# A change to a kernel

A Trainium2 kernel in raw Bass. Each change is traced through the code before it is run; then its result is given, and at the end why.

## The inputs

From the reference program:

~~~python
D_MODEL = 1024
BATCH = 1
SEQ = 1024
DEPTH = 1
HEAD_DIM = 64
SWA_Q_HEADS = 8
SWA_KV_HEADS = 2
SWA_WINDOW = 128
DIL_HEADS = 4
DIL_PAIRS = ((128, 1), (512, 4), (2048, 16))
MEM_HEADS = 4
MEM_LEN = 256
BLOCK = 128
ROPE_THETA = 10000.0
LN_EPS = 1e-5
RMS_EPS = 1e-6
DEEPNORM_ALPHA = (2 * DEPTH) ** 0.25
DEEPNORM_BETA = (8 * DEPTH) ** -0.25
W_A = SWA_Q_HEADS * HEAD_DIM
W_KV_A = SWA_KV_HEADS * HEAD_DIM
W_B = DIL_HEADS * HEAD_DIM
W_C = MEM_HEADS * HEAD_DIM
D_MIX = W_A + W_B + W_C
IN_SPLITS = (W_A, W_KV_A, W_KV_A, W_B, W_B, W_B, W_C, D_MIX)
D_IN = sum(IN_SPLITS)
kernel_name = "hymba_swa_sink_dilated_mem_deepnorm"
_drawn_inputs = setup_inputs
def setup_inputs(seed: int = 0) -> dict:
    key = jax.random.key(seed)
    ks = jax.random.split(key, 10)
    x = jax.random.normal(ks[0], (BATCH, SEQ, D_MODEL), jnp.float32)
    mem = jax.random.normal(ks[1], (BATCH, MEM_LEN, D_MODEL), jnp.float32)
    w_in = jax.random.normal(ks[2], (DEPTH, D_MODEL, D_IN), jnp.float32) * D_MODEL ** -0.5
    b_in = 0.02 * jax.random.normal(ks[3], (DEPTH, D_IN), jnp.float32)
    w_mem = jax.random.normal(ks[4], (DEPTH, D_MODEL, 2 * W_C), jnp.float32) * D_MODEL ** -0.5
    attn_sinks = 0.5 * jax.random.normal(ks[5], (DEPTH, SWA_Q_HEADS), jnp.float32)
    g_branch = 1.0 + 0.05 * jax.random.normal(ks[6], (DEPTH, D_MIX), jnp.float32)
    w_out = (jax.random.normal(ks[7], (DEPTH, D_MIX, D_MODEL), jnp.float32)
             * D_MIX ** -0.5 * DEEPNORM_BETA)
    ln_gain = 1.0 + 0.05 * jax.random.normal(ks[8], (DEPTH, D_MODEL), jnp.float32)
    ln_bias = 0.02 * jax.random.normal(ks[9], (DEPTH, D_MODEL), jnp.float32)
    return {"x": x, "mem": mem, "w_in": w_in, "b_in": b_in, "w_mem": w_mem,
            "attn_sinks": attn_sinks, "g_branch": g_branch, "w_out": w_out,
            "ln_gain": ln_gain, "ln_bias": ln_bias}
def setup_inputs(seed=0):
    import zlib
    import numpy as np
    out = dict(_drawn_inputs(seed))
    spreads = {}
    factors = {'attn_sinks': 8.0, 'g_branch': 3.866, 'ln_bias': 2.858}
    for name, (base, spread) in spreads.items():
        noise = np.random.default_rng([zlib.crc32(name.encode()), seed]).standard_normal(out[name].shape)
        drawn = base * np.exp(spread * noise) if base else spread * noise
        out[name] = __import__('jax').numpy.asarray(drawn.astype(out[name].dtype))
    for name, factor in factors.items():
        out[name] = (out[name] * factor).astype(out[name].dtype)
    return out
~~~

## The kernel

This version passes the check below. Parts that the changes do not touch are left out, as marked.

~~~python
from contextlib import ExitStack
import numpy as np
import concourse.bass as bass
from concourse import mybir
F32 = mybir.dt.float32
F32R = mybir.dt.float32r
ALU = mybir.AluOpType
ACT = mybir.ActivationFunctionType
AX = mybir.AxisListType
P = 128
SEQ = 1024
DM = 1024
MEM = 256
NB = SEQ // P
NBM = MEM // P
KT = DM // P
HD = 64
HA, GA = 8, 2
# ... lines 19 to 22 left out
DEPTH = 1
ALPHA = float((2 * DEPTH) ** 0.25)
# ... lines 25 to 28 left out
C = 256
HALF = 512
W_A, W_KV, W_B, W_C = HA * HD, GA * HD, HB * HD, HC * HD
# ... lines 32 to 37 left out
FT = (W_A + W_B + W_C) // P
# ... lines 39 to 43 left out
def units():
# ... lines 45 to 48 left out
        b = [("b", i, j, 1, i + 1) for j in range(HB)]
        c = [("c", i, 2 * j, 2, NBM) for j in range(HC // 2)]
        out += [a[0], b[0], a[1], b[1], a[2], b[2], a[3], b[3], c[0], c[1]]
# ... lines 52 to 66 stand in the diff
        return [(0, C * (heads - 1) + nk * P)]
    return [(c, min(c + HALF, nk * P)) for c in range(0, nk * P, HALF)]
def prob_tiles(u):
    kind, i, _, heads, nk = UNITS[u]
    if kind == "b":
        return [(0, t, t * P) for t in range(nk)]
    first = i + 1 - nk if kind == "a" else 0
    return [(hh, first + t, hh * C + t * P) for hh in range(heads) for t in range(nk)]
class Plan:
    def __init__(self):
# ... lines 77 to 81 left out
        self.key_jobs = [n for n, (c, _) in enumerate(self.jobs)
                         if self.chunks[c][0] in ("mk", "kva", "kb")]
        self.steps = [("rows", 0), ("rows", 1), ("rows", 2)]
        for n in range(len(self.jobs)):
# ... lines 86 to 88 left out
            if n - 1 in self.key_jobs:
                self.steps.append(("keys", self.key_jobs.index(n - 1)))
        wide, narrow = [], []
        for what, n in self.steps:
            if what == "rows":
# ... lines 94 to 100 stand in the diff
            if v < len(UNITS):
                narrow.append(("q", v))
            if 0 <= v - 1 < len(UNITS):
                wide += [("scores", v - 1, c) for c in range(len(key_chunks(v - 1)))]
            if 0 <= v - 2 < len(UNITS):
                for c in range(-(-len(prob_tiles(v - 2)) // 4)):
# ... lines 107 to 118 stand in the diff
          ident_d, rope_d, mask_a_d, mask_b_d, out):
    plan = Plan()
    jobs, kinds = plan.jobs, plan.chunks
    n_jobs, n_units = len(jobs), len(UNITS)
    with ExitStack() as ctx:
        def sem(name):
# ... lines 125 to 150 stand in the diff
        top = -(-nc.sbuf_base // 32) * 32
        def at(name, shape, dt, offset):
            return nc.alloc_sbuf_tensor_at(name, shape, dt, offset=offset)
        class Region:
            def __init__(self, size):
# ... lines 156 to 162 left out
        x_hi = at("x_hi", [P, KT, SEQ], F32R, r_x.base)
        x_lo = at("x_lo", [P, KT, SEQ], F32R, lo_half)
        wo_hi = at("wo_hi", [P, FT, DM], F32R, r_x.base)
        wo_raw = at("wo_raw", [P, FT, DM], F32, lo_half)
        wo_lo = at("wo_lo", [P, FT, DM], F32R, lo_half)
# ... lines 168 to 180 left out
        zt = at("zt", [P, FT, SEQ], F32, r_z.base)
# ... lines 182 to 187 left out
        gate = [r_s.base + s * 2 * nbytes(KT, P) for s in range(2)]
        g_hi = [at(f"g_hi{s}", [P, KT, P], F32R, o) for s, o in enumerate(gate)]
        g_raw = [at(f"g_raw{s}", [P, KT, P], F32, o + nbytes(KT, P)) for s, o in enumerate(gate)]
        g_lo = [at(f"g_lo{s}", [P, KT, P], F32R, o + nbytes(KT, P)) for s, o in enumerate(gate)]
        gain = at("gain", [P, DM], F32, r_s.base)
        bias = at("bias", [P, DM], F32, r_s.base + nbytes(DM))
        res = [at(f"res{s}", [P, DM], F32, r_s.base + (2 + s) * nbytes(DM)) for s in range(2)]
# ... lines 195 to 209 left out
        gate_e = [at(f"gate_e{s}", [P, HALF], F32, Region(nbytes(HALF)).base) for s in range(2)]
# ... lines 211 to 217 left out
        z_bias, neg_z_bias = small("z_bias", FT), small("neg_z_bias", FT)
        g_col = small("g_col", FT)
# ... lines 220 to 226 left out
        square_out = at("square_out", [P, DM], mybir.dt.bfloat16, Region(2 * DM).base)
        stats, moments = small("stats", 2, 2, 6), small("moments", 2, 2)
        ln_log, ln_rstd, ln_shift = small("ln_log", 2), small("ln_rstd", 2), small("ln_shift", 2)
# ... lines 230 to 237 stand in the diff
            n = turns[key]
            return n, ring[n % len(ring)]
        def slot_of(c):
            return (c + 2) % 3
        def heads_view(ap, n):
            return ap.rearrange("p (h d) -> p h d", h=n)
# ... lines 244 to 247 left out
        def v_tile(u, t, hh):
            kind, _, h0, _, _ = UNITS[u]
# ... lines 250 to 254 left out
        def q_cols(u, hh):
            kind, _, h0, _, _ = UNITS[u]
# ... lines 257 to 268 left out
        block = ctx.enter_context(nc.Block())
        @block.sync
        def _(sp):
            def load_rows(r):
# ... lines 273 to 276 left out
                sp.dma_start(rows[r % 2][:, :], src).then_inc(rows_in[r % 2], 16)
            def load_chunk(c):
                if c >= 3:
                    sp.wait_ge(wide_full, plan.wide["job", plan.last_job[c - 3]] + 1)
                _, of_mem, col, _ = kinds[c]
                src = (w_mem if of_mem else w_in)[0, :, col:col + C]
                src = src.rearrange("(k p) n -> p k n", p=P)
                for h in range(2):
                    k = slice(h * KT // 2, (h + 1) * KT // 2)
                    sp.dma_start(w_raw[slot_of(c)][:, k, :], src[:, k, :])\
                      .then_inc(chunk_in[slot_of(c)][h], 16)
            def load_gate(f):
# ... lines 289 to 295 stand in the diff
            load_rows(0)
            sp.dma_start(ident[:, :], ident_d).then_inc(ident_in, 16)
# ... lines 298 to 303 left out
            sp.dma_start(b_row[:, :], b_in[0, 0:QKV].partition_broadcast(P)).then_inc(bias_in, 16)
            load_rows(4)
            sp.dma_start(rope[:, :, :], rope_d.rearrange("(b p) d -> p b d", p=P)).then_inc(rope_in, 16)
# ... lines 307 to 311 left out
            with nc.allow_non_contiguous_dma(reason="one value per partition"):
                sp.dma_start(z_bias[:, :], b_in[0, COL_Z:].rearrange("(f p) -> p f", p=P))\
                  .then_inc(gate_cols_in, 16)
                sp.dma_start(g_col[:, :], g_branch[0].rearrange("(f p) -> p f", p=P))\
                  .then_inc(gate_cols_in, 16)
            sp.dma_start(sink_row[:, :], sinks[0].partition_broadcast(P)).then_inc(sinks_in, 16)
            sp.dma_start(mask_a[:, :], mask_a_d).then_inc(masks_in, 16)
            sp.dma_start(mask_b[:, :], mask_b_d).then_inc(masks_in, 16)
            for c in range(4, len(kinds)):
# ... lines 321 to 328 stand in the diff
                if i >= 2:
                    sp.wait_ge(stored[i % 2], 16 * (i // 2))
                sp.dma_start(res[i % 2][:, :], x[0, i * P:(i + 1) * P, :]).then_inc(res_in[i % 2], 16)
            load_residual(0)
            load_residual(1)
            for i in range(NB):
                sp.wait_ge(finished, i + 1)
                sp.dma_start(out[0, i * P:(i + 1) * P, :], res[i % 2][:, :]).then_inc(stored[i % 2], 16)
                if i + 2 < NB:
                    load_residual(i + 2)
            for s in range(2):
# ... lines 340 to 352 stand in the diff
                    n, bank = bank_of(narrow, plan.narrow, ("rows", r, h))
                    if n >= 2:
                        pe.wait_ge(narrow_read[n % 2], n // 2)
# ... lines 356 to 359 left out
            def project(n):
# ... lines 361 to 363 left out
                pe.wait_ge(narrow_read[split % 2], split // 2 + 1)
                _, bank = bank_of(wide, plan.wide, ("job", n))
# ... lines 366 to 368 left out
                cols = slice(i * P, (i + 1) * P)
                for h in range(2):
                    pe.wait_ge(chunk_rounded, 2 * c + h + 1)
                    pe.wait_ge(chunk_split, 2 * c + h + 1)
                    for k in range(h * KT // 2, (h + 1) * KT // 2):
                        dst = bank[:, 0:C]
                        pe.matmul(dst, t_hi[:, k, cols], w_hi[s][:, k, :], start=(k == 0), stop=False)
                        pe.matmul(dst, t_hi[:, k, cols], w_lo[s][:, k, :], start=False, stop=False)
                        mm = pe.matmul(dst, t_lo[:, k, cols], w_hi[s][:, k, :], start=False, stop=(k == KT - 1))
                mm.then_inc(wide_full, 1)
            def transpose_keys(k):
                _, heads = key_dst(k)
                if k < NBM:
                    pe.wait_ge(h_read, plan.key_jobs[k] + 1)
# ... lines 383 to 385 left out
                if n >= 2:
                    pe.wait_ge(narrow_read[n % 2], n // 2)
                for h in range(heads):
                    twice = keys2[k % 2][:, h, :, :].rearrange("p a d -> p (a d)")
                    t = pe.transpose(bank[:, h * P:(h + 1) * P], twice, ident[:, :])
                t.then_inc(narrow_full, 1)
# ... lines 392 to 411 stand in the diff
                if n >= 2:
                    pe.wait_ge(narrow_read[n % 2], n // 2)
                pe.wait_ge(q_twice, u + 1)
                for hh in range(heads):
                    twice = q2[u % 2][:, hh, :, :].rearrange("p a d -> p (a d)")
                    t = pe.transpose(bank[:, hh * P:(hh + 1) * P], twice, ident[:, :])
                t.then_inc(narrow_full, 1)
            def score(u):
# ... lines 420 to 432 stand in the diff
                            dst = bank[:, hh * C:hh * C + nk * P]
                            keys = k_a[:, h // (HA // GA), (i + 1 - nk) * P:(i + 1) * P]
                        elif kind == "b":
                            dst, keys = bank[:, 0:hi - lo], k_b[:, h, lo:hi]
                        else:
                            dst, keys = bank[:, hh * C:(hh + 1) * C], k_c[:, h, :]
                        pe.matmul(dst, q_hi[u % 2][:, hh * P:(hh + 1) * P], keys, start=True, stop=False)
                        mm = pe.matmul(dst, q_lo[u % 2][:, hh * P:(hh + 1) * P], keys, start=False, stop=True)
                    mm.then_inc(wide_full, 1)
            def transpose_probs(u):
                pe.wait_ge(probs_ready, u + 1)
                tiles = prob_tiles(u)
                for c, _ in plan.pt_chunks(u):
                    n, bank = bank_of(narrow, plan.narrow, ("probs", u, c))
                    if n >= 2:
                        pe.wait_ge(narrow_read[n % 2], n // 2)
                    for j, (_, _, col) in enumerate(tiles[4 * c:4 * c + 4]):
                        t = pe.transpose(bank[:, j * P:(j + 1) * P], prob[u % 2][:, col:col + P], ident[:, :])
                    t.then_inc(narrow_full, 1)
            def times_v(u):
                heads = UNITS[u][3]
# ... lines 454 to 467 stand in the diff
            def transpose_y(i):
                pe.wait_ge(o_scaled, i + 1)
                for h in range(2):
                    n, bank = bank_of(narrow, plan.narrow, ("y", i, h))
                    if n >= 2:
                        pe.wait_ge(narrow_read[n % 2], n // 2)
                    for j in range(4):
# ... lines 475 to 514 stand in the diff
            def chunk_hi(c):
                s = slot_of(c)
                for h in range(2):
                    act.wait_ge(chunk_in[s][h], 16 * (c // 3 + 1))
                    k = slice(h * KT // 2, (h + 1) * KT // 2)
                    act.activation(w_hi[s][:, k, :], w_raw[s][:, k, :], ACT.Copy).then_inc(chunk_rounded, 1)
            def rows_hi(r):
                for h in range(2):
                    act.wait_ge(narrow_full, plan.narrow["rows", r, h] + 1)
                    _, bank = bank_of(narrow, plan.narrow, ("rows", r, h))
                    dst, i = (mem_hi, r) if r < NBM else (x_hi, r - NBM)
# ... lines 526 to 528 left out
            def keys_hi(k):
                dst, heads = key_dst(k)
                act.wait_ge(narrow_full, plan.narrow["keys", k] + 1)
                _, bank = bank_of(narrow, plan.narrow, ("keys", k))
                act.activation(dst, bank[:, 0:heads * P].rearrange("p (h t) -> p h t", h=heads), ACT.Copy)\
                   .then_inc(keys_rounded, 1)
            def gate_hi(f):
                act.wait_ge(gate_in[f % 2], 16 * (f // 2 + 1))
                act.activation(g_hi[f % 2][:, :, :], g_raw[f % 2][:, :, :], ACT.Copy).then_inc(gate_rounded, 1)
# ... lines 538 to 541 left out
            for what, n in plan.steps:
# ... lines 543 to 546 left out
                else:
                    for c, job in split_at.items():
                        if job == n:
                            chunk_hi(c)
                    if n == n_jobs - 4:
# ... lines 552 to 569 stand in the diff
                _, bank = bank_of(narrow, plan.narrow, ("q", u))
                if u >= 2:
                    act.wait_ge(wide_full, scores_turn(u - 2) + 1)
                act.activation(q_hi[u % 2][:, 0:heads * P], bank[:, 0:heads * P], ACT.Copy, scale=SCALE)\
                   .then_inc(q_rounded, 1)
            def unit_exp(u):
                kind, _, _, heads, nk = UNITS[u]
                s, r = u % 2, u % 4
                act.wait_ge(neg_max, u + 1)
                if kind == "c":
                    _, bank = bank_of(wide, plan.wide, ("scores", u, 0))
                    if u >= 2:
                        act.wait_ge(narrow_full, probs_turn(u - 2) + 1)
                if u >= 4:
                    act.wait_ge(o_done, u - 3)
                for hh in range(heads):
                    cols = slice(hh * C, hh * C + nk * P)
                    src = bank[:, cols] if kind == "c" else prob[s][:, cols]
                    e = act.activation(prob[s][:, cols], src, ACT.Exp, bias=nb[:, r, hh:hh + 1],
                                       accum_out=den[:, r, hh:hh + 1])
                e.then_inc(probs_ready, 1)
                if kind == "a":
                    act.wait_ge(sink_gap_ready, a_index[u] + 1)
                    act.activation(gap_exp[:, r, :], gap[:, r, :], ACT.Exp).then_inc(sink_exp_ready, 1)
            def unit_pt(u):
                for c, w in plan.pt_chunks(u):
                    if w % 2 == 0:
                        act.wait_ge(narrow_full, plan.narrow["probs", u, c] + 1)
                        n, bank = bank_of(narrow, plan.narrow, ("probs", u, c))
                        if w >= 4:
                            act.wait_ge(pv_done, plan.pt_unit[w - 4] + 1)
                        size = P * len(prob_tiles(u)[4 * c:4 * c + 4])
                        act.activation(prob_t[w % 4][:, 0:size], bank[:, 0:size], ACT.Copy).then_inc(narrow_read[n % 2], 1)
            def block_rms(i):
                act.wait_ge(o_done, UB * (i + 1))
                for j, (lo, n) in enumerate(((0, W_A), (W_A, W_B), (W_A + W_B, W_C))):
                    sqr = act.activation(square_out[:, lo:lo + n], qo[:, i, lo:lo + n], ACT.Square, scale=float(n) ** -0.5,
                                         accum_out=sq[:, i % 2, j:j + 1])
                sqr.then_inc(squares, 1)
                act.wait_ge(squares, i + 1)
# ... lines 610 to 638 stand in the diff
                    act.activation(ln_log[:, s:s + 1], moments[:, s, 1:2], ACT.Ln, bias=LN_EPS).then_inc(ln_logged, 1)
# ... lines 640 to 646 stand in the diff
                    act.activation(res[s][:, :], res[s][:, :], ACT.Identity, bias=ln_shift[:, s:s + 1],
                                   scale=ln_rstd[:, s:s + 1]).then_inc(normed, 1)
        @block.vector
        def _(dve):
            def rows_lo(r):
                for h in range(2):
# ... lines 653 to 655 left out
                    ks, cols = slice(4 * h, 4 * h + 4), slice(i * P, (i + 1) * P)
                    dve.tensor_tensor(lo[:, ks, cols], bank[:, :].rearrange("p (k t) -> p k t", k=4),
                                      f32(hi[:, ks, cols]), ALU.subtract).then_inc(narrow_read[n % 2], 1)
            def keys_lo(k):
                dst, heads = key_dst(k)
# ... lines 661 to 665 left out
            def finish_job(n):
# ... lines 667 to 690 left out
                if kind in ("kva", "kb", "q"):
# ... lines 692 to 701 left out
                    half = HD // 2
# ... lines 703 to 707 left out
                    if k is not None:
                        shape = [P, nh, 2, HD]
                        dve.tensor_tensor(keys2[k % 2][:, 0:nh, :, :], r3.unsqueeze(2).to_broadcast(shape),
                                          s3.unsqueeze(2).to_broadcast(shape), ALU.add).then_inc(keys_rotated, 1)
# ... lines 712 to 714 left out
            for what, n in plan.steps:
                {"rows": rows_lo, "job": finish_job, "keys": keys_lo}[what](n)
            dve.wait_ge(gate_cols_in, 32)
# ... lines 718 to 734 stand in the diff
                n, bank = bank_of(narrow, plan.narrow, ("q", u))
                if u >= 2:
                    dve.wait_ge(wide_full, scores_turn(u - 2) + 1)
                dve.scalar_tensor_tensor(q_lo[u % 2][:, 0:heads * P], bank[:, 0:heads * P], SCALE,
                                         f32(q_hi[u % 2][:, 0:heads * P]), ALU.mult, ALU.subtract)\
                   .then_inc(narrow_read[n % 2], 1)
            def unit_max(u):
                kind, i, h0, heads, nk = UNITS[u]
# ... lines 743 to 745 left out
                if kind == "c":
                    dve.wait_ge(wide_full, plan.wide["scores", u, 0] + 1)
                    _, bank = bank_of(wide, plan.wide, ("scores", u, 0))
# ... lines 749 to 778 left out
            def unit_pt(u):
                for c, w in plan.pt_chunks(u):
                    if w % 2 == 1:
                        dve.wait_ge(narrow_full, plan.narrow["probs", u, c] + 1)
                        n, bank = bank_of(narrow, plan.narrow, ("probs", u, c))
                        if w >= 4:
                            dve.wait_ge(pv_done, plan.pt_unit[w - 4] + 1)
                        size = P * len(prob_tiles(u)[4 * c:4 * c + 4])
                        dve.tensor_copy(prob_t[w % 4][:, 0:size], bank[:, 0:size]).then_inc(narrow_read[n % 2], 1)
            def unit_out(u):
                kind, i, _, heads, _ = UNITS[u]
                r = u % 4
                dve.wait_ge(probs_ready, u + 1)
                total = den
                if kind == "a":
                    dve.wait_ge(sink_exp_ready, a_index[u] + 1)
                    dve.tensor_tensor(den_all[:, r, :], den[:, r, :], gap_exp[:, r, :], ALU.add)\
                       .then_inc(den_sum, 1)
                    dve.wait_ge(den_sum, a_index[u] + 1)
                    total = den_all
                dve.reciprocal(rden[:, r, 0:heads], total[:, r, 0:heads]).then_inc(den_rcp, 1)
                dve.wait_ge(den_rcp, u + 1)
# ... lines 801 to 841 stand in the diff
                        n, bank = bank_of(narrow, plan.narrow, ("y", i, h))
# ... lines 843 to 849 stand in the diff
                    for h in range(2):
                        bs = dve.bn_stats(stats[:, s, h, :], res[s][:, h * HALF:(h + 1) * HALF])
# ... lines 852 to 858 stand in the diff
                    dve.scalar_tensor_tensor(ln_shift[:, s:s + 1], moments[:, s, 0:1], -1.0, ln_rstd[:, s:s + 1],
                                             ALU.mult, ALU.mult).then_inc(ln_shift_ready, 1)
        @block.gpsimd
        def _(pool):
            for c in range(len(kinds)):
                s = slot_of(c)
                for h in range(2):
                    pool.wait_ge(chunk_rounded, 2 * c + h + 1)
# ... lines 867 to 876 stand in the diff
                    pool.wait_ge(narrow_full, plan.narrow["q", u - 2] + 1)
                q = heads_view(qo[:, i, q_cols(u, 0):q_cols(u, 0) + heads * HD], heads)
                pool.tensor_copy(q2[u % 2][:, 0:heads, :, :], q.unsqueeze(2).to_broadcast([P, heads, 2, HD]))\
                    .then_inc(q_twice, 1)
            pool.wait_ge(q_rotated, 3 * NB)
            pool.wait_ge(h_read, n_jobs)
            unit_q_twice(0)
# ... lines 884 to 896 stand in the diff
                        pool.wait_ge(ln_in, 32)
                    pool.wait_ge(normed, i + 1)
                    pool.tensor_tensor(res[s][:, :], res[s][:, :], gain[:, :], ALU.mult).then_inc(gained, 1)
                    pool.wait_ge(gained, i + 1)
                    pool.tensor_tensor(res[s][:, :], res[s][:, :], bias[:, :], ALU.add).then_inc(finished, 1)
# ... lines 902 to 930 left out
~~~

## The check

Each version is built for the chip and then run in the instruction-level simulator with its race detector on. The run must end, and the outputs must be finite and agree with the reference within bounds. A version can fail by a data race, a semaphore race, a deadlock, NaN or inf, wrong values, a read of memory that it has not written, or a refusal by the build. The simulator fills memory that was never written with NaN and refuses most reads of bytes that still belong to an earlier tile.

## Change 1, to the kernel above

~~~diff
--- before.py
+++ after.py
@@ -52,15 +52,28 @@
     return out
 UNITS = units()
 UB = len(UNITS) // NB
-AT_RMS, AT_SCALE, AT_Y, AT_YSPLIT, AT_OUT = UB + 3, UB + 4, UB + 5, UB + 6, UB + 7
-AT_RES0, AT_RES1 = AT_OUT + 5, AT_OUT + 10
-AT_STATS, AT_NORM = AT_OUT + 11, AT_OUT + 12
-ITERATIONS = UB * (NB - 1) + AT_NORM + 1
-WO_FIRST = 5
-PIECES = 10
-def block_at(v, at):
-    i, r = divmod(v - at, UB)
-    return i if r == 0 and 0 <= i < NB else None
+GATE_ITERATIONS = 2
+GATES = 2 * FT
+WO_FIRST = GATE_ITERATIONS * GATES + 2
+WO_TILES = 2
+OUT_ITERATIONS = [6] * (NB - 3) + [9, 6, 1]
+OUT_AT = [WO_FIRST + FT // WO_TILES]
+for block in range(1, NB):
+    OUT_AT.append(max(OUT_AT[-1] + OUT_ITERATIONS[block - 1], UB * (block + 1) + 8))
+RMS_AT = [v - 4 for v in OUT_AT]
+SCALE_AT = [v - 3 for v in OUT_AT]
+Y_AT = [v - 2 for v in OUT_AT]
+YSPLIT_AT = [v - 1 for v in OUT_AT]
+RES_AT = [[v + -(-n // 2) for v, n in zip(OUT_AT, OUT_ITERATIONS)],
+          [v + n for v, n in zip(OUT_AT, OUT_ITERATIONS)]]
+STATS_AT = RES_AT[1]
+NORM_AT = [v + 1 for v in STATS_AT]
+ITERATIONS = NORM_AT[-1] + 1
+def block_at(v, stage_at):
+    return stage_at.index(v) if v in stage_at else None
+def wo_tiles(v):
+    first = (v - WO_FIRST) * WO_TILES
+    return list(range(first, first + WO_TILES)) if 0 <= first < FT else []
 def key_chunks(u):
     kind, _, _, heads, nk = UNITS[u]
     if kind != "b":
@@ -94,7 +107,6 @@
                 narrow += [("rows", n, h) for h in range(2)]
             else:
                 (narrow if what == "keys" else wide).append((what, n))
-        wide += [("gate", n) for n in range(2 * FT)]
         self.pt_unit = []
         self.pt = {}
         for v in range(ITERATIONS):
@@ -107,12 +119,12 @@
                     self.pt[v - 2, c] = len(self.pt_unit)
                     self.pt_unit.append(v - 2)
                     narrow.append(("probs", v - 2, c))
-            if block_at(v, AT_Y) is not None:
-                narrow += [("y", block_at(v, AT_Y), h) for h in range(2)]
+            if block_at(v, Y_AT) is not None:
+                narrow += [("y", block_at(v, Y_AT), h) for h in range(2)]
         self.wide = {key: n for n, key in enumerate(wide)}
         self.narrow = {key: n for n, key in enumerate(narrow)}
         for n, key in enumerate(wide):
-            assert key[0] != "scores" or wide[n - 3][0] == "gate" or wide[n - 3][1] <= key[1] - 2
+            assert key[0] != "scores" or wide[n - 3][0] == "job" or wide[n - 3][1] <= key[1] - 2
     def pt_chunks(self, u):
         return [(c, self.pt[u, c]) for c in range(-(-len(prob_tiles(u)) // 4))]
 def layer(nc, x, mem, w_in, b_in, w_mem, sinks, g_branch, w_out, ln_gain, ln_bias,
@@ -125,26 +137,27 @@
             return ctx.enter_context(nc.semaphore(name))
         ident_in, bias_in, rope_in = sem("ident_in"), sem("bias_in"), sem("rope_in")
         gate_cols_in, sinks_in, masks_in = sem("gate_cols_in"), sem("sinks_in"), sem("masks_in")
-        wo_in, ln_in = sem("wo_in"), sem("ln_in")
+        wo_in, ln_in = [sem(f"wo_in{k}") for k in range(FT)], sem("ln_in")
         rows_in = [sem(f"rows_in{s}") for s in range(2)]
         chunk_in = [[sem(f"chunk_in{s}{h}") for h in range(2)] for s in range(3)]
         gate_in = [sem(f"gate_in{s}") for s in range(2)]
         res_in = [sem(f"res_in{s}") for s in range(2)]
         stored = [sem(f"stored{s}") for s in range(2)]
         wide_full, narrow_full = sem("wide_full"), sem("narrow_full")
+        gate_full, out_full = sem("gate_full"), sem("out_full")
         narrow_read = [sem(f"narrow_read{b}") for b in range(2)]
         rows_rounded, chunk_rounded, chunk_split = sem("rows_rounded"), sem("chunk_rounded"), sem("chunk_split")
         gate_rounded, gate_split, h_read = sem("gate_rounded"), sem("gate_split"), sem("h_read")
         rope_parts, keys_rotated, q_rotated = sem("rope_parts"), sem("keys_rotated"), sem("q_rotated")
         keys_rounded, negated, gate_exp = sem("keys_rounded"), sem("negated"), sem("gate_exp")
-        gate_plus_one, gate_inverted, gate_done = sem("gate_plus_one"), sem("gate_inverted"), sem("gate_done")
+        gate_logged, gate_sigmoid, gate_done = sem("gate_logged"), sem("gate_sigmoid"), sem("gate_done")
         q_twice, q_rounded, row_max = sem("q_twice"), sem("q_rounded"), sem("row_max")
         neg_max, sink_gap_ready, sink_exp_ready = sem("neg_max"), sem("sink_gap_ready"), sem("sink_exp_ready")
         probs_ready, pv_done, den_sum = sem("probs_ready"), sem("pv_done"), sem("den_sum")
         den_rcp, o_done = sem("den_rcp"), sem("o_done")
         squares, rms_logged, rms_ready = sem("squares"), sem("rms_logged"), sem("rms_ready")
         o_scaled, y_rounded, y_split = sem("o_scaled"), sem("y_rounded"), sem("y_split")
-        wo_rounded, wo_split, out_full = sem("wo_rounded"), sem("wo_split"), sem("out_full")
+        wo_rounded, wo_split = sem("wo_rounded"), sem("wo_split")
         res_sum, ln_part, ln_stats = sem("res_sum"), sem("ln_part"), sem("ln_stats")
         ln_logged, ln_rstd_ready, ln_shift_ready = sem("ln_logged"), sem("ln_rstd_ready"), sem("ln_shift_ready")
         normed, gained, finished = sem("normed"), sem("gained"), sem("finished")
@@ -230,8 +243,8 @@
         assert top <= nc.sbuf_usable_end, top
         wide = [ctx.enter_context(nc.psum_tensor(f"wide{b}", [P, HALF], F32)) for b in range(3)]
         narrow = [ctx.enter_context(nc.psum_tensor(f"narrow{b}", [P, HALF], F32)) for b in range(2)]
-        o_ps = [ctx.enter_context(nc.psum_tensor(f"o_ps{b}", [P, HALF], F32)) for b in range(2)]
-        out_ps = ctx.enter_context(nc.psum_tensor("out_ps", [P, HALF], F32))
+        long_ps = [ctx.enter_context(nc.psum_tensor(f"long_ps{b}", [P, HALF], F32)) for b in range(2)]
+        o_ps = ctx.enter_context(nc.psum_tensor("o_ps", [P, HALF], F32))
         def f32(ap):
             return ap.bitcast(F32)
         def bank_of(ring, turns, key):
@@ -289,7 +302,7 @@
                 if f < 2:
                     sp.wait_ge(wide_full, plan.wide["job", plan.last_job[6]] + 1)
                 else:
-                    sp.wait_ge(wide_full, plan.wide["gate", 2 * (f - 2) + 1] + 1)
+                    sp.wait_ge(gate_full, 2 * (f - 2) + 2)
                 src = w_in[0, :, COL_Z + f * P:COL_Z + (f + 1) * P]
                 sp.dma_start(g_raw[f % 2][:, :, :], src.rearrange("(k p) n -> p k n", p=P))\
                   .then_inc(gate_in[f % 2], 16)
@@ -321,8 +334,9 @@
                 load_chunk(c)
             for f in range(FT):
                 load_gate(f)
-            sp.wait_ge(wide_full, plan.wide["gate", 2 * FT - 1] + 1)
-            sp.dma_start(wo_raw[:, :, :], w_out[0].rearrange("(k p) n -> p k n", p=P)).then_inc(wo_in, 16)
+            sp.wait_ge(gate_full, GATES)
+            for k in range(FT):
+                sp.dma_start(wo_raw[:, k, :], w_out[0, k * P:(k + 1) * P, :]).then_inc(wo_in[k], 16)
             sp.dma_start(gain[:, :], ln_gain[0].partition_broadcast(P)).then_inc(ln_in, 16)
             sp.dma_start(bias[:, :], ln_bias[0].partition_broadcast(P)).then_inc(ln_in, 16)
             def load_residual(i):
@@ -340,13 +354,6 @@
                 sp.wait_ge(stored[s], 16 * (NB // 2))
         @block.tensor
         def _(pe):
-            def three_passes(dst, pairs):
-                last = len(pairs) - 1
-                for n, (s_hi, s_lo, m_hi, m_lo) in enumerate(pairs):
-                    pe.matmul(dst, s_hi, m_hi, start=(n == 0), stop=False)
-                    pe.matmul(dst, s_hi, m_lo, start=False, stop=False)
-                    mm = pe.matmul(dst, s_lo, m_hi, start=False, stop=(n == last))
-                return mm
             def transpose_rows(r):
                 pe.wait_ge(rows_in[r % 2], 16 * (r // 2 + 1))
                 for h in range(2):
@@ -392,20 +399,24 @@
             pe.wait_ge(ident_in, 16)
             for what, n in plan.steps:
                 {"rows": transpose_rows, "job": project, "keys": transpose_keys}[what](n)
-            for f in range(FT):
-                pe.wait_ge(gate_rounded, f + 1)
-                pe.wait_ge(gate_split, f + 1)
-                for h in range(2):
-                    n = 2 * f + h
-                    _, bank = bank_of(wide, plan.wide, ("gate", n))
-                    if n < 3:
-                        pe.wait_ge(h_read, n_jobs + n - 2)
-                    else:
-                        pe.wait_ge(gate_done, n - 2)
-                    cols = slice(h * HALF, (h + 1) * HALF)
-                    three_passes(bank[:, :], [(g_hi[f % 2][:, k, :], g_lo[f % 2][:, k, :], x_hi[:, k, cols],
-                                               x_lo[:, k, cols]) for k in range(KT)])\
-                        .then_inc(wide_full, 1)
+            def gate_products(v, part):
+                n, step = divmod(v, GATE_ITERATIONS)
+                f, h = divmod(n, 2)
+                shares = 2 * GATE_ITERATIONS
+                share = 2 * step + part
+                if share == 0:
+                    pe.wait_ge(gate_rounded, f + 1)
+                    pe.wait_ge(gate_split, f + 1)
+                    if n >= 2:
+                        pe.wait_ge(gate_done, n - 1)
+                cols = slice(h * HALF, (h + 1) * HALF)
+                dst = long_ps[n % 2][:, :]
+                for k in range(share * KT // shares, (share + 1) * KT // shares):
+                    pe.matmul(dst, g_hi[f % 2][:, k, :], x_hi[:, k, cols], start=(k == 0), stop=False)
+                    pe.matmul(dst, g_hi[f % 2][:, k, :], x_lo[:, k, cols], start=False, stop=False)
+                    mm = pe.matmul(dst, g_lo[f % 2][:, k, :], x_hi[:, k, cols], start=False, stop=(k == KT - 1))
+                if share == shares - 1:
+                    mm.then_inc(gate_full, 1)
             def transpose_q(u):
                 heads = UNITS[u][3]
                 n, bank = bank_of(narrow, plan.narrow, ("q", u))
@@ -420,13 +431,14 @@
                 kind, i, h0, heads, nk = UNITS[u]
                 split = plan.narrow["q", u]
                 pe.wait_ge(narrow_read[split % 2], split // 2 + 1)
+                if u == 0:
+                    pe.wait_ge(h_read, n_jobs)
+                    last = plan.narrow["keys", len(plan.key_jobs) - 1]
+                    pe.wait_ge(narrow_read[last % 2], last // 2 + 1)
                 if u >= 2:
                     pe.wait_ge(probs_ready, u - 1)
                 for c, (lo, hi) in enumerate(key_chunks(u)):
-                    n, bank = bank_of(wide, plan.wide, ("scores", u, c))
-                    since = n - plan.wide["scores", 0, 0]
-                    if since < 3:
-                        pe.wait_ge(gate_done, 2 * FT + since - 2)
+                    _, bank = bank_of(wide, plan.wide, ("scores", u, c))
                     for hh in range(heads):
                         h = h0 + hh
                         if kind == "a":
@@ -454,14 +466,14 @@
                 for c, _ in plan.pt_chunks(u):
                     n = plan.narrow["probs", u, c]
                     pe.wait_ge(narrow_read[n % 2], n // 2 + 1)
-                if u >= 2:
-                    pe.wait_ge(o_done, u - 1)
+                if u >= 1:
+                    pe.wait_ge(o_done, u)
                 tiles = prob_tiles(u)
                 for hh in range(heads):
                     mine = [(n, t) for n, (h, t, _) in enumerate(tiles) if h == hh]
                     for n, t in mine:
                         w = plan.pt[u, n // 4] % 4
-                        mm = pe.matmul(o_ps[u % 2][:, hh * HD:(hh + 1) * HD],
+                        mm = pe.matmul(o_ps[:, hh * HD:(hh + 1) * HD],
                                        prob_t[w][:, (n % 4) * P:(n % 4 + 1) * P], v_tile(u, t, hh),
                                        start=(n == mine[0][0]), stop=(n == mine[-1][0]))
                 mm.then_inc(pv_done, 1)
@@ -475,40 +487,44 @@
                         f = 4 * h + j
                         t = pe.transpose(bank[:, j * P:(j + 1) * P], qo[:, i, f * P:(f + 1) * P], ident[:, :])
                     t.then_inc(narrow_full, 1)
-            def project_out(i, piece):
-                half, p = divmod(piece, PIECES // 2)
+            def out_products(i, share, shares):
                 passes = [(y_hi[:, i, k, :], wo_hi, k) for k in range(FT)] + \
                          [(y_hi[:, i, k, :], wo_lo, k) for k in range(FT)] + \
                          [(y_lo[:, k, i * P:(i + 1) * P], wo_hi, k) for k in range(FT)]
-                if p == 0:
-                    pe.wait_ge(y_split, i + 1)
-                    pe.wait_ge(wo_split, FT)
-                    if 2 * i + half:
-                        pe.wait_ge(res_sum, 2 * i + half)
-                size = -(-len(passes) // (PIECES // 2))
-                for n in range(p * size, min((p + 1) * size, len(passes))):
-                    y, w, k = passes[n]
-                    mm = pe.matmul(out_ps[:, :], y, w[:, k, half * HALF:(half + 1) * HALF],
-                                   start=(n == 0), stop=(n == len(passes) - 1))
-                if p == PIECES // 2 - 1:
-                    mm.then_inc(out_full, 1)
-            pe.wait_ge(h_read, n_jobs)
-            last = plan.narrow["keys", len(plan.key_jobs) - 1]
-            pe.wait_ge(narrow_read[last % 2], last // 2 + 1)
+                total = 2 * len(passes)
+                for n in range(share * total // shares, (share + 1) * total // shares):
+                    half, p = divmod(n, len(passes))
+                    if n == 0:
+                        pe.wait_ge(y_split, i + 1)
+                        pe.wait_ge(wo_split, FT)
+                    if p == 0 and i == 0:
+                        pe.wait_ge(gate_done, GATES - 1 + half)
+                    if p == 0 and i > 0:
+                        pe.wait_ge(res_sum, 2 * i + half - 1)
+                    y, w, k = passes[p]
+                    mm = pe.matmul(long_ps[half][:, :], y, w[:, k, half * HALF:(half + 1) * HALF],
+                                   start=(p == 0), stop=(p == len(passes) - 1))
+                    if p == len(passes) - 1:
+                        mm.then_inc(out_full, 1)
+            def filler(v, part):
+                if v < GATE_ITERATIONS * GATES:
+                    gate_products(v, part)
+                for i in range(NB):
+                    if OUT_AT[i] <= v < OUT_AT[i] + OUT_ITERATIONS[i]:
+                        out_products(i, 2 * (v - OUT_AT[i]) + part, 2 * OUT_ITERATIONS[i])
             for v in range(ITERATIONS):
+                if 0 <= v - 1 < n_units:
+                    score(v - 1)
+                filler(v, 0)
                 if v < n_units:
                     transpose_q(v)
-                if 0 <= v - 1 < n_units:
-                    score(v - 1)
                 if 0 <= v - 2 < n_units:
                     transpose_probs(v - 2)
+                filler(v, 1)
                 if 0 <= v - 3 < n_units:
                     times_v(v - 3)
-                if block_at(v, AT_Y) is not None:
-                    transpose_y(block_at(v, AT_Y))
-                for p in range(PIECES):
-                    if block_at(v, AT_OUT + p) is not None:
-                        project_out(block_at(v, AT_OUT + p), p)
+                if block_at(v, Y_AT) is not None:
+                    transpose_y(block_at(v, Y_AT))
         @block.scalar
         def _(act):
             nc.scalar.preload_act_table_set("natural_log_exp_and_others")
@@ -552,18 +568,17 @@
                         gate_hi(0)
                     if n == n_jobs - 3:
                         gate_hi(1)
-            act.wait_ge(negated, 2)
-            for f in range(FT):
-                for h in range(2):
-                    n = 2 * f + h
-                    act.wait_ge(wide_full, plan.wide["gate", n] + 1)
-                    _, bank = bank_of(wide, plan.wide, ("gate", n))
-                    if n >= 2:
-                        act.wait_ge(gate_done, n - 1)
-                    act.activation(gate_e[n % 2][:, :], bank[:, :], ACT.Exp, bias=neg_z_bias[:, f:f + 1], scale=-1.0)\
-                       .then_inc(gate_exp, 1)
-                if f + 2 < FT:
-                    gate_hi(f + 2)
+            def half_sigmoid(n):
+                e = gate_e[n % 2][:, :]
+                if n >= 2:
+                    act.wait_ge(gate_done, n - 1)
+                act.wait_ge(gate_full, n + 1)
+                act.activation(e, long_ps[n % 2][:, :], ACT.Exp, bias=neg_z_bias[:, n // 2:n // 2 + 1], scale=-1.0)\
+                   .then_inc(gate_exp, 1)
+                act.wait_ge(gate_exp, n + 1)
+                act.activation(e, e, ACT.Ln, bias=1.0).then_inc(gate_logged, 1)
+                act.wait_ge(gate_logged, n + 1)
+                act.activation(e, e, ACT.Exp, scale=-1.0).then_inc(gate_sigmoid, 1)
             def unit_q_hi(u):
                 heads = UNITS[u][3]
                 act.wait_ge(narrow_full, plan.narrow["q", u] + 1)
@@ -610,29 +625,33 @@
                 act.activation(rms_log[:, i % 2, :], sq[:, i % 2, :], ACT.Ln, bias=RMS_EPS).then_inc(rms_logged, 1)
                 act.wait_ge(rms_logged, i + 1)
                 act.activation(rms[:, i % 2, :], rms_log[:, i % 2, :], ACT.Exp, scale=-0.5).then_inc(rms_ready, 1)
+            act.wait_ge(negated, 2)
             for v in range(ITERATIONS):
+                if 0 <= v - 1 < n_units:
+                    unit_exp(v - 1)
                 if v < n_units:
                     unit_q_hi(v)
-                if 0 <= v - 1 < n_units:
-                    unit_exp(v - 1)
                 if 0 <= v - 2 < n_units:
                     unit_pt(v - 2)
-                if 0 <= v - WO_FIRST < FT:
-                    k = v - WO_FIRST
-                    if k == 0:
-                        act.wait_ge(wo_in, 16)
-                        act.wait_ge(gate_cols_in, 32)
+                if v % GATE_ITERATIONS == GATE_ITERATIONS - 1 and v < GATE_ITERATIONS * GATES:
+                    half_sigmoid(v // GATE_ITERATIONS)
+                f, since = divmod(v, 2 * GATE_ITERATIONS)
+                if since == GATE_ITERATIONS and 1 <= f < FT - 1:
+                    gate_hi(f + 1)
+                for k in wo_tiles(v):
+                    act.wait_ge(gate_cols_in, 32)
+                    act.wait_ge(wo_in[k], 16)
                     act.activation(wo_hi[:, k, :], wo_raw[:, k, :], ACT.Copy, scale=g_col[:, k:k + 1])\
                        .then_inc(wo_rounded, 1)
-                i = block_at(v, AT_RMS)
+                i = block_at(v, RMS_AT)
                 if i is not None:
                     block_rms(i)
-                i = block_at(v, AT_YSPLIT)
+                i = block_at(v, YSPLIT_AT)
                 if i is not None:
                     n = plan.narrow["y", i, 1]
                     act.wait_ge(narrow_read[n % 2], n // 2 + 1)
                     act.activation(y_hi[:, i, :, :], zt[:, :, i * P:(i + 1) * P], ACT.Copy).then_inc(y_rounded, 1)
-                i = block_at(v, AT_STATS)
+                i = block_at(v, STATS_AT)
                 if i is not None:
                     s = i % 2
                     act.wait_ge(ln_stats, i + 1)
@@ -640,7 +659,7 @@
                     act.wait_ge(ln_logged, i + 1)
                     act.activation(ln_rstd[:, s:s + 1], ln_log[:, s:s + 1], ACT.Exp, scale=-0.5)\
                        .then_inc(ln_rstd_ready, 1)
-                i = block_at(v, AT_NORM)
+                i = block_at(v, NORM_AT)
                 if i is not None:
                     s = i % 2
                     act.wait_ge(ln_shift_ready, i + 1)
@@ -718,17 +737,11 @@
             dve.wait_ge(sinks_in, 16)
             dve.tensor_scalar(neg_z_bias[:, :], z_bias[:, :], -1.0, None, ALU.mult).then_inc(negated, 1)
             dve.tensor_scalar(neg_sink[:, :], sink_row[:, :], -1.0, None, ALU.mult).then_inc(negated, 1)
-            for n in range(2 * FT):
+            def half_silu(n):
                 f, h = divmod(n, 2)
-                _, bank = bank_of(wide, plan.wide, ("gate", n))
-                e = gate_e[n % 2]
-                dve.wait_ge(gate_exp, n + 1)
-                dve.tensor_scalar(e[:, :], e[:, :], 1.0, None, ALU.add).then_inc(gate_plus_one, 1)
-                dve.wait_ge(gate_plus_one, n + 1)
-                dve.reciprocal(e[:, :], e[:, :]).then_inc(gate_inverted, 1)
-                dve.wait_ge(gate_inverted, n + 1)
-                dve.scalar_tensor_tensor(zt[:, f, h * HALF:(h + 1) * HALF], bank[:, :], z_bias[:, f:f + 1], e[:, :],
-                                         ALU.add, ALU.mult).then_inc(gate_done, 1)
+                dve.wait_ge(gate_sigmoid, n + 1)
+                dve.scalar_tensor_tensor(zt[:, f, h * HALF:(h + 1) * HALF], long_ps[n % 2][:, :], z_bias[:, f:f + 1],
+                                         gate_e[n % 2][:, :], ALU.add, ALU.mult).then_inc(gate_done, 1)
             def unit_q_lo(u):
                 heads = UNITS[u][3]
                 dve.wait_ge(q_rounded, u + 1)
@@ -801,41 +814,42 @@
                 dve.wait_ge(pv_done, u + 1)
                 col = q_cols(u, 0)
                 dve.tensor_tensor(heads_view(qo[:, i, col:col + heads * HD], heads),
-                                  heads_view(o_ps[u % 2][:, 0:heads * HD], heads),
+                                  heads_view(o_ps[:, 0:heads * HD], heads),
                                   rden[:, r, 0:heads].unsqueeze(2).to_broadcast([P, heads, HD]), ALU.mult)\
                    .then_inc(o_done, 1)
             dve.wait_ge(negated, 2)
             dve.wait_ge(masks_in, 32)
             for v in range(ITERATIONS):
-                for at_res, half in ((AT_RES0, 0), (AT_RES1, 1)):
-                    i = block_at(v, at_res)
+                if 0 <= v - 4 < n_units:
+                    unit_out(v - 4)
+                if v % GATE_ITERATIONS == 0 and 0 < v <= GATE_ITERATIONS * GATES:
+                    half_silu(v // GATE_ITERATIONS - 1)
+                if 0 <= v - 1 < n_units:
+                    unit_max(v - 1)
+                if v < n_units:
+                    unit_q_lo(v)
+                if 0 <= v - 2 < n_units:
+                    unit_pt(v - 2)
+                for half in range(2):
+                    i = block_at(v, RES_AT[half])
                     if i is not None:
                         cols = slice(half * HALF, (half + 1) * HALF)
                         dve.wait_ge(res_in[i % 2], 16 * (i // 2 + 1))
                         dve.wait_ge(out_full, 2 * i + half + 1)
-                        dve.scalar_tensor_tensor(res[i % 2][:, cols], res[i % 2][:, cols], ALPHA, out_ps[:, :],
+                        dve.scalar_tensor_tensor(res[i % 2][:, cols], res[i % 2][:, cols], ALPHA, long_ps[half][:, :],
                                                  ALU.mult, ALU.add).then_inc(res_sum, 1)
-                if v < n_units:
-                    unit_q_lo(v)
-                if 0 <= v - 1 < n_units:
-                    unit_max(v - 1)
-                if 0 <= v - 2 < n_units:
-                    unit_pt(v - 2)
-                if 0 <= v - 3 < n_units:
-                    unit_out(v - 3)
-                if 0 <= v - WO_FIRST < FT:
-                    k = v - WO_FIRST
+                for k in wo_tiles(v)[1::2]:
                     dve.wait_ge(wo_rounded, k + 1)
                     dve.scalar_tensor_tensor(wo_lo[:, k, :], wo_raw[:, k, :], g_col[:, k:k + 1], f32(wo_hi[:, k, :]),
                                              ALU.mult, ALU.subtract).then_inc(wo_split, 1)
-                i = block_at(v, AT_SCALE)
+                i = block_at(v, SCALE_AT)
                 if i is not None:
                     dve.wait_ge(rms_ready, i + 1)
                     for j, (lo, n) in enumerate(((0, W_A), (W_A, W_B), (W_A + W_B, W_C))):
                         ts = dve.tensor_scalar(qo[:, i, lo:lo + n], qo[:, i, lo:lo + n], rms[:, i % 2, j:j + 1], None,
                                                ALU.mult)
                     ts.then_inc(o_scaled, 1)
-                i = block_at(v, AT_Y)
+                i = block_at(v, Y_AT)
                 if i is not None:
                     for h in range(2):
                         dve.wait_ge(narrow_full, plan.narrow["y", i, h] + 1)
@@ -843,7 +857,7 @@
                         z = zt[:, 4 * h:4 * h + 4, i * P:(i + 1) * P]
                         dve.tensor_tensor(z, bank[:, :].rearrange("p (f t) -> p f t", f=4), z, ALU.mult)\
                            .then_inc(narrow_read[n % 2], 1)
-                i = block_at(v, AT_STATS)
+                i = block_at(v, STATS_AT)
                 if i is not None:
                     s = i % 2
                     dve.wait_ge(res_sum, 2 * i + 2)
@@ -852,7 +866,7 @@
                     bs.then_inc(ln_part, 1)
                     dve.wait_ge(ln_part, i + 1)
                     dve.bn_aggr(moments[:, s, :], stats[:, s, :, :]).then_inc(ln_stats, 1)
-                i = block_at(v, AT_NORM)
+                i = block_at(v, NORM_AT)
                 if i is not None:
                     s = i % 2
                     dve.wait_ge(ln_rstd_ready, i + 1)
@@ -867,10 +881,12 @@
                     k = slice(h * KT // 2, (h + 1) * KT // 2)
                     pool.tensor_tensor(w_lo[s][:, k, :], w_raw[s][:, k, :], f32(w_hi[s][:, k, :]), ALU.subtract)\
                         .then_inc(chunk_split, 1)
-            for f in range(FT):
+            def gate_lo(f):
                 pool.wait_ge(gate_rounded, f + 1)
                 pool.tensor_tensor(g_lo[f % 2][:, :, :], g_raw[f % 2][:, :, :], f32(g_hi[f % 2][:, :, :]),
                                    ALU.subtract).then_inc(gate_split, 1)
+            gate_lo(0)
+            gate_lo(1)
             def unit_q_twice(u):
                 _, i, _, heads, _ = UNITS[u]
                 if u >= 2:
@@ -884,13 +900,20 @@
             for v in range(ITERATIONS):
                 if v + 1 < n_units:
                     unit_q_twice(v + 1)
-                i = block_at(v, AT_YSPLIT)
+                f, since = divmod(v, 2 * GATE_ITERATIONS)
+                if since == GATE_ITERATIONS and 1 <= f < FT - 1:
+                    gate_lo(f + 1)
+                for k in wo_tiles(v)[0::2]:
+                    pool.wait_ge(wo_rounded, k + 1)
+                    pool.scalar_tensor_tensor(wo_lo[:, k, :], wo_raw[:, k, :], g_col[:, k:k + 1], f32(wo_hi[:, k, :]),
+                                              ALU.mult, ALU.subtract).then_inc(wo_split, 1)
+                i = block_at(v, YSPLIT_AT)
                 if i is not None:
                     pool.wait_ge(y_rounded, i + 1)
                     cols = slice(i * P, (i + 1) * P)
                     pool.tensor_tensor(y_lo[:, :, cols], zt[:, :, cols], f32(y_hi[:, i, :, :]), ALU.subtract)\
                         .then_inc(y_split, 1)
-                i = block_at(v, AT_NORM)
+                i = block_at(v, NORM_AT)
                 if i is not None:
                     s = i % 2
                     if i == 0:
~~~

### Trace

**1. Hunks in order.**
- Constants: per-stage lists replace `AT_*`; `block_at` becomes a list lookup; `wo_tiles` gives two tiles per trip.
- Plan: gates leave the `wide` ring; `Y_AT` places the "y" turns; the assert now accepts "job".
- Semaphores: `wo_in` is a list of `FT`; `gate_full`, `gate_logged` and `gate_sigmoid` are new.
- PSUM: `long_ps[2]` and one `o_ps` replace `o_ps[2]` and `out_ps`.
- sync: gate loads wait on `gate_full`; `w_out` loads in eight pieces.
- tensor: `gate_products`, `out_products` and `filler` are new; `score` moves before `transpose_q`; the `h_read` wait moves into `score(0)`; `times_v` waits on the previous `o_done`.
- scalar: `half_sigmoid` (Exp, Ln, Exp); `unit_exp` before `unit_q_hi`.
- vector: `half_silu`; `unit_out` at v-4; `unit_max` before `unit_q_lo`; odd `wo_lo` tiles.
- gpsimd: gate splits enter the loop; even `wo_lo` tiles.

**2. Schedule numbers.** `UB` = 10 and `FT` = 8 (1024/128). `GATES` = 16, `WO_FIRST` = 34, `OUT_ITERATIONS` = [6,6,6,6,6,9,6,1]. `OUT_AT` = [38,44,50,56,62,68,78,88]. `RMS_AT` = [34,40,46,52,58,64,74,84]. `Y_AT` = [36,…,66,76,86]. Second-half residuals: [44,50,56,62,68,77,84,89]. First halves: [41,47,53,59,65,73,81,89]. `ITERATIONS` = 91. The last unit, 79, leaves `unit_out` at v=83, inside the range. Output ranges 38–43, 44–49, …, 68–76, 78–83 and 88 do not overlap, and gates end at v=31.

**3. Is a block finished before its RMS?** Block i's last unit is 10i+9, written at v=10i+13. Block 5: 63 against 64; block 6: 73 against 74; block 7: 83 against 84. ACT also has `act.wait_ge(o_done, UB * (i + 1))`, so correctness rests on the wait and the numbers show no cycle.

**4. PSUM total and rings.** Banks: 3 wide, 2 narrow, 2 long, 1 `o_ps`, so eight of eight. The narrow order in the plan per trip is q, probs, y; PE issues `transpose_q`, `transpose_probs`, `transpose_y`, the same order. Wide holds jobs, then scores, in PE order. Are the first score banks free of job readers? `pe.wait_ge(h_read, n_jobs)` in `score(0)` precedes any score matmul. Later ones have `probs_ready, u - 1`, and the assert keeps the third-previous turn at unit u-2 or older.

**5. Gate halves, traced.** Half n runs at v=2n, 2n+1 with shares 0..3 of two k each, `start` at k=0 and `stop` at k=7; share 3 increments `gate_full`. ACT at v=2n+1 waits n+1, DVE at v=2n+2 waits `gate_sigmoid` n+1. PE for half n waits `gate_done` n-1, so half n-2 has left `long_ps[n%2]`. n=2: wait 1, met by `half_silu(0)` at v=2, PE at v=4. n=15: wait 14, from half 13 at v=28, PE at v=30. ACT and DVE read the same bank only through `gate_sigmoid`, so no bank collision occurs. `gate_e[n%2]` is rewritten after `gate_done, n - 1`, and each in-place step waits on the last.

**6. Weights for the gates.** `gate_hi(f+1)` falls at v=4f+2 for f=1..6, so gate 2 at v=6 and gate 7 at v=26. `load_gate(2)` waits `gate_full` 2, complete at v=3; `load_gate(7)` waits 12, complete at v=23. PE needs gate 2 at v=8 and gate 7 at v=28. Gates 0 and 1 are rounded in the prologue and split by `gate_lo(0)`, `gate_lo(1)`. Slot reuse follows PE's reads through `gate_full` and the DMA.

**7. Does `w_out` land on live x?** `wo_raw` and `wo_lo` share `x_lo`, `wo_hi` shares `x_hi`. x now lives until v=31. SP waits `gate_full, GATES` first, and ACT writes `wo_hi` after `wo_in[k]`. `gain`, `bias` and `res` fill the same 16 KiB as the two gate slots and load after the same wait. No attention buffer could sit there before, because `wo` and `res` were already live during attention. `zt` is now written during attention, but it was live throughout it before, so no attention buffer can share it.

**8. `wo_split` from two engines.** Can different increments meet one wait? The only wait is `pe.wait_ge(wo_split, FT)`: eight increments exist, four from each engine, and all eight are needed. It is unambiguous. The pool operation reads `wo_raw` and `wo_hi` after `wo_rounded`, and ACT waited for `g_col` and the DMA before that. All operands are SBUF; writing `wo_lo` over `wo_raw` is elementwise at equal addresses. Whether `scalar_tensor_tensor` is offered on this engine the Trainium skill does not say; no printed line refuses it. Some risk stays here.

**9. Output products.** 48 matmuls over 12 shares, four each: half 0 ends in trip +2, half 1 starts at share 6. For nine trips, share 8 covers 21..23 and share 9 starts half 1 at 24; residual 0 is read at +5. For one trip, 24 each. Block 0 waits `gate_done` 15 and 16: halves 14 and 15, the last users of banks 0 and 1. Block i waits `res_sum` 2i-1 and 2i: the previous block's readers of the same banks. DVE increments half 0 then half 1. At v=89 both residuals run in that order.

**10. Single `o_ps`.** `times_v(u)` at v=u+3 waits `o_done` u, from `unit_out(u-1)` at the top of DVE trip u+3, which waits `pv_done` u from PE trip u+2. No cycle. Heads finish one after another, so a later `start` clearing the bank's bits harms no open group; the Trainium skill's PSUM page limits that harm to groups still open.

**11. Reordered queues and deadlock.** PE trip v: `score(v-1)` needs `unit_q_lo(v-1)`, DVE trip v-1. DVE `unit_max(v-1)` needs that score; ACT `unit_exp(v-1)` needs that max; `unit_q_hi(v)` and `unit_q_lo(v)` follow. A second probability chunk needs `q(v)` read, which DVE does before its `unit_pt`. `prob_t` reuse reaches back at the closest to unit u-2, whose `times_v` is PE trip v-1. `unit_exp(u)` needs `unit_out(u-4)`, DVE trip u, one before. Every wait points to an earlier trip or an earlier stage of the same trip. `unit_max`'s waits are left out; `unit_out(u-3)` still precedes `unit_max(u)`, as before.

**12. Values.** exp(-ln(1+exp(-z))) is the sigmoid. z has a spread near one, so Exp stays small, and Ln and Exp are both in the preloaded set. The residual, scale and bias indices agree with the old ones.

**13. Weighing.** No fault was met. The riskiest new access is PE's first output matmul into `long_ps`, closed by `pe.wait_ge(gate_done, GATES - 1 + half)`. The remaining doubt is a build refusal of the gpsimd `scalar_tensor_tensor`. The forecast is a pass.

Verdict before the run: it passes the check (chance of passing: 85 in 100).

### Result

The version was refused by the build.

~~~text
ValueError: I-8294: Engine Pool is invalid for TensorScalarPtr instruction. Must be DVE. A scalar_tensor_tensor runs only on the Vector engine (DVE), and the compiler refuses the program. Use nc.vector.scalar_tensor_tensor
  line 951, in kernel: layer(nc, *args, out)
  line 875, in layer: @block.gpsimd
  line 908, in _: pool.scalar_tensor_tensor(wo_lo[:, k, :], wo_raw[:, k, :], g_col[:, k:k + 1], f32(wo_hi[:, k, :]),
~~~

## Trying a fix

Step 8 left this doubt open. Line 908, `pool.scalar_tensor_tensor(wo_lo[:, k, :], ...)`, is the refused Pool TensorScalarPtr, called for the even tiles of `wo_tiles(v)[0::2]`. The repair supplies scale-then-subtract in two Pool `tensor_tensor` calls, ordered by a semaphore, so that the two-engine split stays.

~~~diff
--- before.py
+++ after.py
@@ -158,5 +158,5 @@
         squares, rms_logged, rms_ready = sem("squares"), sem("rms_logged"), sem("rms_ready")
         o_scaled, y_rounded, y_split = sem("o_scaled"), sem("y_rounded"), sem("y_split")
-        wo_rounded, wo_split = sem("wo_rounded"), sem("wo_split")
+        wo_rounded, wo_scaled, wo_split = sem("wo_rounded"), sem("wo_scaled"), sem("wo_split")
         res_sum, ln_part, ln_stats = sem("res_sum"), sem("ln_part"), sem("ln_stats")
         ln_logged, ln_rstd_ready, ln_shift_ready = sem("ln_logged"), sem("ln_rstd_ready"), sem("ln_shift_ready")
@@ -906,6 +906,9 @@
                 for k in wo_tiles(v)[0::2]:
                     pool.wait_ge(wo_rounded, k + 1)
-                    pool.scalar_tensor_tensor(wo_lo[:, k, :], wo_raw[:, k, :], g_col[:, k:k + 1], f32(wo_hi[:, k, :]),
-                                              ALU.mult, ALU.subtract).then_inc(wo_split, 1)
+                    pool.tensor_tensor(wo_raw[:, k, :], wo_raw[:, k, :], g_col[:, k:k + 1].to_broadcast([P, DM]),
+                                       ALU.mult).then_inc(wo_scaled, 1)
+                    pool.wait_ge(wo_scaled, k // 2 + 1)
+                    pool.tensor_tensor(wo_lo[:, k, :], wo_raw[:, k, :], f32(wo_hi[:, k, :]), ALU.subtract)\
+                        .then_inc(wo_split, 1)
                 i = block_at(v, YSPLIT_AT)
                 if i is not None:
~~~

Pool already runs `tensor_tensor` with multiply and subtract, and a broadcast input in `tensor_copy`. ACT has finished reading `wo_raw` when `wo_rounded` reaches k + 1, so the in-place product is ordered. Even tiles give `wo_scaled` counts 1 to 4, and `wo_split` still reaches 8. The new risks are a refusal of the broadcast operand in Pool `tensor_tensor` and a fault elsewhere in the large reordering that the build refusal hid. Both look small, so a pass is likely. Chance of passing: 86 in 100.

The patched version passed the check.

The run confirms that Pool accepts the two `tensor_tensor` calls, the broadcast of `g_col` included, and that the reordered schedule behind the refusal passes; the patched version was not run on a chip. The patch cures the fault and keeps the split over two engines. It gives up the single instruction per even tile: Pool now makes two passes with one wait between them, and `wo_raw` is overwritten in place.

## Why change 1 failed

The rule comes from the build: a `scalar_tensor_tensor` is accepted on `dve` only. Shapes, memories and waits play no part, since the same call on the same buffers stands on `dve` for the odd tiles. Before the change `dve` split all eight `wo` tiles, and the printed `pool` arithmetic was `tensor_tensor` alone.

On a chip. The build refuses this version, so no program exists and nothing reaches a chip.

The trace in hindsight. Step 8 reached the exact call and let it go on the ground that "no printed line refuses it." Legality was assumed because no rule against it had been found. Step 13 kept it as a doubt and still forecast a pass.

The printed code gave a hint, not proof: each `scalar_tensor_tensor` printed before the change is issued by `dve`, while `pool` subtracts with plain `tensor_tensor`, as for `w_lo` and `g_lo`. The added call was the first of its kind on that engine in the printed lines.

Step 13's "No fault was met" is false: the refused call had been met in step 8. What it says of PE's first output matmul into `long_ps` holds, since the wait on `gate_done` closes that access.

Step 11 says that every wait points to an earlier trip or stage, but parts of `unit_max` and other bodies are left out, so that claim covers the printed lines alone. The patched version keeps the same schedule there and did not deadlock.

To carry over. When a change moves an instruction to another engine, check that this engine accepts that instruction at all, apart from its operands and waits; `scalar_tensor_tensor` is refused on Pool. A first use of an operation on an engine, with no rule found for it, is an open question: it may be refused, as this call was, or accepted, as the broadcast operand of the patch was.
